# A change to a kernel

A Trainium2 kernel in Tile. Each change is traced through the code before it is run; then its result is given, and at the end why.

## The inputs

From the reference program:

~~~python
D_MODEL = 1024
BATCH = 1
SEQ = 256
DEPTH = 1
CHUNK = 64
Q_BLOCK = 128
EPS = 1e-6
ROPE_THETA = 10000.0
DA_HEADS = 4
DA_HEAD_DIM = 64
DA_V_DIM = 2 * DA_HEAD_DIM
DA_QK_WIDTH = DA_HEADS * 2 * DA_HEAD_DIM
DA_WIDTH = DA_HEADS * DA_V_DIM
HG_HEADS = 4
HG_KEY_DIM = 128
HG_V_DIM = 128
HG_WIDTH = HG_HEADS * HG_KEY_DIM
N_BRANCHES = 2
IN_SPLITS = [DA_QK_WIDTH, DA_QK_WIDTH, DA_WIDTH,
             HG_WIDTH, HG_WIDTH, HG_HEADS * HG_V_DIM, HG_HEADS * HG_V_DIM,
             D_MODEL, D_MODEL]
IN_COLS = sum(IN_SPLITS)
N_EXPERTS = 32
TOP_K = 4
D_EXPERT = D_MODEL
SWIGLU_LIMIT = 7.0
SWIGLU_ALPHA = 1.702
MOE_BLOCK = 256
kernel_name = "hybrid_diffattn_hgrn2_moe_block"
_drawn_inputs = setup_inputs
def setup_inputs(seed: int = 0) -> dict:
    key = jax.random.key(seed)
    ks = jax.random.split(key, 32)
    nrm = lambda k, shape, s: jax.random.normal(k, shape, jnp.float32) * s
    gain = lambda k, shape: 1.0 + 0.05 * jax.random.normal(k, shape, jnp.float32)
    L, D, E = DEPTH, D_MODEL, N_EXPERTS
    return {
        "x": nrm(ks[0], (BATCH, SEQ, D), 1.0),
        "c": nrm(ks[1], (BATCH, D), 1.0),
        "w_mod": nrm(ks[2], (L, D, 6 * D), 0.5 * D ** -0.5),
        "b_mod": nrm(ks[3], (L, 6 * D), 0.02),
        "norm_pre_mix": gain(ks[4], (L, D)),
        "norm_post_mix": gain(ks[5], (L, D)),
        "w_in": nrm(ks[6], (L, D, IN_COLS), D ** -0.5),
        "da_lambda_q1": nrm(ks[7], (L, DA_HEAD_DIM), 0.1),
        "da_lambda_k1": nrm(ks[8], (L, DA_HEAD_DIM), 0.1),
        "da_lambda_q2": nrm(ks[9], (L, DA_HEAD_DIM), 0.1),
        "da_lambda_k2": nrm(ks[10], (L, DA_HEAD_DIM), 0.1),
        "da_subln": gain(ks[11], (L, DA_V_DIM)),
        "hg_lb_logits": nrm(ks[12], (L + 1, HG_WIDTH), 0.1),
        "hg_norm": gain(ks[13], (L, HG_V_DIM)),
        "w_branch_a": nrm(ks[14], (L, DA_WIDTH, D), DA_WIDTH ** -0.5),
        "w_branch_b": nrm(ks[15], (L, HG_HEADS * HG_V_DIM, D), (HG_HEADS * HG_V_DIM) ** -0.5),
        "w_out": nrm(ks[16], (L, D, D), D ** -0.5),
        "norm_pre_ffn": gain(ks[17], (L, D)),
        "norm_post_ffn": gain(ks[18], (L, D)),
        "router_w": nrm(ks[19], (L, D, E), D ** -0.5),
        "router_b": nrm(ks[20], (L, E), 0.01),
        "w_gate_up": nrm(ks[21], (L, E, D, 2 * D_EXPERT), D ** -0.5),
        "b_gate_up": nrm(ks[22], (L, E, 2 * D_EXPERT), 0.02),
        "w_down": nrm(ks[23], (L, E, D_EXPERT, D), D_EXPERT ** -0.5),
        "b_down": nrm(ks[24], (L, E, D), 0.02),
    }
def setup_inputs(seed=0):
    import zlib
    import numpy as np
    out = dict(_drawn_inputs(seed))
    spreads = {}
    factors = {'da_lambda_q1': 2.699,
     'da_lambda_k1': 3.796,
     'da_lambda_q2': 8.0,
     'da_lambda_k2': 7.882,
     'hg_lb_logits': 5.893,
     'norm_post_ffn': 3.997,
     'router_b': 3.634,
     'b_gate_up': 8.0,
     'b_down': 8.0}
    for name, (base, spread) in spreads.items():
        noise = np.random.default_rng([zlib.crc32(name.encode()), seed]).standard_normal(out[name].shape)
        drawn = base * np.exp(spread * noise) if base else spread * noise
        out[name] = __import__('jax').numpy.asarray(drawn.astype(out[name].dtype))
    for name, factor in factors.items():
        out[name] = (out[name] * factor).astype(out[name].dtype)
    return out
~~~

## The kernel

This version passes the check below. Parts that the changes do not touch are left out, as marked.

~~~python
import math
from collections import deque
from contextlib import ExitStack, nullcontext
import numpy as np
import concourse.bass as bass
import concourse.tile as tile
from concourse import mybir
from concourse.masks import make_identity
from concourse._compat import with_exitstack
F32 = mybir.dt.float32
F32R = mybir.dt.float32r
BF16 = mybir.dt.bfloat16
I32 = mybir.dt.int32
AF = mybir.ActivationFunctionType
ALU = mybir.AluOpType
AX = mybir.AxisListType
ET = mybir.EngineType
PSUM = bass.MemoryType.PSUM
P = 128
D = 1024
S = 256
KD = D // P
NT = S // P
NE = 32
TOPK = 4
DFF = 1024
H = 4
EPS = 1e-6
LIMIT = 7.0
ALPHA = 1.702
LAMBDA_INIT = 0.8 - 0.6 * math.exp(0.0)
CH = 64
C = 64
CA = 96
U = 32
EB = 2
BIG = 3.0e38
NA = 16
# ... lines 39 to 44 stand in the diff
    nc = tc.nc
    const = ctx.enter_context(tc.tile_pool(name="const", bufs=1, side="left"))
    arena = ctx.enter_context(tc.tile_pool(name="arena", bufs=1, side="left"))
    small = ctx.enter_context(tc.tile_pool(name="small", bufs=4, side="left"))
    lctx = ExitStack()
    late = lctx.enter_context(tc.tile_pool(name="late", bufs=1, side="right"))
    psa = ctx.enter_context(tc.tile_pool(name="psa", bufs=4, space=PSUM))
    psb = ctx.enter_context(tc.tile_pool(name="psb", bufs=2, space=PSUM))
    psc = ctx.enter_context(tc.tile_pool(name="psc", bufs=2, space=PSUM))
    def bank(pool, *shape):
        t = pool.tile([P, 512], F32, name="bank")
        if not shape:
            return t
        if len(shape) == 2:
            return t[:, : shape[0] * shape[1]].rearrange("p (a b) -> p a b", b=shape[1])
        return t[:, : shape[0]]
    piece = lambda i, dt=F32: (arena if i < NA else mo).tile([P, 2048], dt, name="piece", tag=f"ar{i}", bufs=1)
    held = {}
    def ar(i):
        if i not in held:
            held[i] = piece(i)
        return held[i]
    slots = deque()
    def use(*pieces):
        slots.clear()
        slots.extend(pieces)
    def chunk(src, *shape):
        v = part(spot(), 0, *shape)
        nc.sync.dma_start(v, src)
        return v
    def spot():
        slots.rotate(-1)
        return piece(slots[-1])
    def part(t, off, *shape):
        t = ar(t) if isinstance(t, int) else t
        v = t[:, off : off + int(np.prod(shape))]
        if len(shape) == 2:
            return v.rearrange("p (a b) -> p a b", b=shape[1])
        if len(shape) == 3:
            return v.rearrange("p (a b c) -> p a b c", b=shape[1], c=shape[2])
        return v
    ordered = {}
    def seq(engine, f):
        with tc.issue_after(ordered[engine].ins) if engine in ordered else nullcontext():
            ordered[engine] = f()
    V, A, T, G_ = "vector", "scalar", "tensor", "gpsimd"
    now = lambda engine, f: f()
    parts = deque((11, 12, 13))
    def split(v, n, m, order=False):
        hi = late.tile([P, 2048], F32R, name="hi", bufs=3).rearrange("p (a b) -> p a b", b=m)
        (seq if order else now)(A, lambda: nc.scalar.copy(hi, v))
        lo = piece(parts[0], F32R).rearrange("p (a b) -> p a b", b=m)
        parts.rotate(-1)
        (seq if order else now)(V, lambda: nc.vector.tensor_tensor(lo, v, hi.bitcast(F32), ALU.subtract))
        return hi, lo
    def split_between(v, m, before):
        hi = late.tile([P, 2048], F32R, name="hi", bufs=3).rearrange("p (a b) -> p a b", b=m)
        lo = piece(parts[0], F32R).rearrange("p (a b) -> p a b", b=m)
        parts.rotate(-1)
        for i in range(2):
            before(i)
            h = slice(2 * i, 2 * i + 2)
            seq(A, lambda: nc.scalar.copy(hi[:, h], v[:, h]))
            seq(V, lambda: nc.vector.tensor_tensor(lo[:, h], v[:, h], hi[:, h].bitcast(F32), ALU.subtract))
        return hi, lo
    def mm3(out, lhs, rhs, start, stop):
        (ah, al), (bh, bl) = lhs, rhs
        nc.tensor.matmul(out, ah, bh, start=start, stop=False, skip_group_check=True)
        nc.tensor.matmul(out, ah, bl, start=False, stop=False, skip_group_check=True)
        return nc.tensor.matmul(out, al, bh, start=False, stop=stop, skip_group_check=True)
    rows = lambda ap, r0, n: ap[r0 : r0 + n * P, :].rearrange("(k p) n -> p k n", p=P)
    as_rows = lambda ap: ap.rearrange("(r q) -> r q", q=P)
    one_row = lambda ap: ap.rearrange("(o q) -> o q", o=1)
    x = const.tile([P, NT, D], F32, name="x")
# ... lines 119 to 124 left out
    vec_rows += [(8 * i, 8 * i + 8, n) for i, n in enumerate(("norm_pre_mix", "norm_pre_ffn", "norm_post_mix", "norm_post_ffn"))]
    def mod_loads(h, between=()):
        ws, between = [], list(between)
        for i in range(KD // 2):
            w = part(piece(slots.popleft()), 0, 2, 2, 512)
            for m in range(2):
                nc.sync.dma_start(w[:, m], rows(a["w_mod"], 2 * P * i, 2)[:, :, 512 * (2 * m + h) : 512 * (2 * m + h + 1)])
                for r0, r1, n in between[:2]:
                    nc.sync.dma_start(vec[r0:r1], as_rows(a[n]))
# ... lines 134 to 138 left out
    ident = const.tile([P, P], F32, name="ident")
    make_identity(nc, ident)
    mhalf = const.tile([P, 8], F32, name="mhalf")
    nc.gpsimd.memset(mhalf, -0.5)
# ... lines 143 to 145 left out
    nc.gpsimd.affine_select(out=lower, in_=ones, pattern=[[1, P]], compare_op=ALU.is_gt, fill=0.0,
                            base=0, channel_multiplier=-1)
    iota = const.tile([P, S + CA], F32, name="iota")
    nc.gpsimd.iota(iota, pattern=[[1, S + CA]], base=1, channel_multiplier=0, allow_small_or_imprecise_dtypes=True)
    xn2 = const.tile([P, NT, D], F32, name="xn2")
    acc = const.tile([P, NT, D], F32, name="acc")
    gw2 = const.tile([P, KD], F32, name="gw2")
    s2 = late.tile([P, D], F32, name="s2")
    bgu = const.tile([96, 2 * DFF], BF16, name="bgu")
    sel = const.tile([96, NE], BF16, name="sel")
# ... lines 156 to 159 left out
    posm = const.tile([P, NT, NE], F32, name="posm")
    gates = const.tile([P, NT, NE], F32, name="gates")
    counts = const.tile([1, NE + 1], I32, name="counts")
    homes = {"s0": (0, 0), "s1": (0, 1024), "s3": (1, 0), "s7": (1, 1024), "s4": (7, 0), "s8": (7, 1024),
             "s2": (s2, 0), "sx0": (xn2[:, 0], 0), "sx1": (xn2[:, 1], 0), "s5": (acc[:, 0], 0), "s6": (acc[:, 1], 0)}
    home = lambda n, *shape: part(*homes[n], *shape)
    t4 = lambda n: home(n, H, S)
    turn = {}
    def rot(n, *shape):
        t, off, size, bufs = {"t0": (4, 0, 512, 2), "t1": (4, 1024, 512, 2), "t2": (5, 0, 512, 2), "at": (5, 1024, 256, 2)}[n]
        turn[n] = (turn.get(n, -1) + 1) % bufs
        return part(t, off + size * turn[n], *shape)
    def rstd_of(ss, n, dim):
        v = small.tile([P, 8], F32, name="rs_v")[:, :n]
        r = small.tile([P, 8], F32, name="rs_r")[:, :n]
        nc.vector.tensor_scalar(v, ss, 1.0 / dim, EPS, ALU.mult, ALU.add)
        nc.gpsimd.tensor_tensor(r, v, mhalf[:, :n], ALU.pow)
        return r
    def square_mean(junk, v, ms):
        return nc.scalar.activation(junk, v, AF.Square, scale=D**-0.5, accum_out=ms)
    def rstd_of_halves(ms, order=False):
        v = small.tile([P, 1], F32, name="rh_v")
        r = small.tile([P, 1], F32, name="rh_r")
        (seq if order else now)(V, lambda: nc.vector.scalar_tensor_tensor(v, ms[:, 0:1], EPS, ms[:, 1:2], ALU.add, ALU.add))
        nc.gpsimd.tensor_tensor(r, v, mhalf[:, 0:1], ALU.pow)
        return r
    pt = bank(psb, KD)
    nc.tensor.transpose(pt, crow, ident[0:KD, 0:KD])
    csil = late.tile([P, KD], F32, name="csil")
    first = nc.scalar.activation(csil, pt, AF.Sigmoid)
    nc.vector.tensor_tensor(csil, pt, csil, ALU.mult)
    csx = late.tile([P, KD, 32], F32, name="csx")
    nc.vector.tensor_copy(csx, csil.unsqueeze(2).to_broadcast([P, KD, 32]))
    ssx = late.tile([P, NT], F32, name="ssx")
    with tc.issue_after(first.ins):
        for t in range(NT):
            nc.scalar.activation(part(2, t * D, D), x[:, t], AF.Square, accum_out=ssx[:, t : t + 1])
    rx = rstd_of(ssx, NT, D)
# ... lines 198 to 200 left out
    def mod_part(pm, i, w):
        for j in range(4):
            last = nc.tensor.matmul(pm[32 * j : 32 * j + 32], csx[:, 2 * i + j % 2], w[:, j // 2, j % 2], start=i == 0, stop=i == KD // 2 - 1)
        return last
    def mod_half(h, pm):
        m = late.tile([P, 512], F32, name="modrow")
        seq(A, lambda: nc.scalar.copy(m, pm))
        ptm = bank(psb, 4, P)
        for i in range(4):
            seq(T, lambda: nc.tensor.transpose(ptm[:, i], m[:, i * P : (i + 1) * P], ident))
        src = ptm.rearrange("p i (m k r) -> p k m i r", m=2, k=2)[..., 0]
        of_half = lambda v: v.rearrange("p (m k) -> p m k", m=2)[:, :, 4 * h : 4 * h + 4]
        seq(V, lambda: nc.vector.tensor_tensor(of_half(modc[:, 0:16]), src[:, 0], of_half(b_sh1_sc1), ALU.add))
        seq(V, lambda: nc.vector.tensor_tensor(of_half(modc[:, 0:16]), of_half(modc[:, 0:16]), src[:, 1], ALU.add))
        ks = slice(4 * h, 4 * h + 4)
        seq(V, lambda: nc.vector.scalar_tensor_tensor(sa1[:, ks], sc1[:, ks], 1.0, npm[:, ks], ALU.add, ALU.mult))
    def transposed_cols(src, kp, pool):
        ph = bank(pool, 2, S)
        for k in range(2):
            for t in range(NT):
                nc.tensor.transpose(ph[:, k, t * P : (t + 1) * P], src[:, t, (2 * kp + k) * P : (2 * kp + k + 1) * P], ident)
        return ph
    hTh, hTl = (part(piece(i, F32R), 0, KD, S) for i in (14, 15))
    def normed(kp, ph, engine):
        f = late.tile([P, 512], F32, name="f", bufs=2).rearrange("p (k s) -> p k s", k=2)
        for i in range(2):
            ki = slice(2 * kp + i, 2 * kp + i + 1)
            if engine is A:
                seq(A, lambda: nc.scalar.activation(f[:, i], ph[:, i], AF.Identity, bias=sh1[:, ki], scale=sa1[:, ki]))
# ... lines 230 to 232 left out
    def normed_split(kp, f):
        ks = slice(2 * kp, 2 * kp + 2)
# ... lines 235 to 238 left out
    def win_half(i, kh, order=False):
# ... lines 240 to 242 left out
    def proj(w):
        pp = [bank(psa) for t in range(NT)]
        for kh, (wh, wl) in enumerate(w):
            for t in range(NT):
                ts = slice(t * P, (t + 1) * P)
                for k in range(4):
                    K = 4 * kh + k
                    mm3(pp[t], (hTh[:, K, ts], hTl[:, K, ts]), (wh[:, k], wl[:, k]), K == 0, K == KD - 1)
        return pp
    def proj_T(pp, kh, w, hs=range(H), ks=range(4)):
        wh, wl = w
        for h in hs:
            hs = slice(h * P, (h + 1) * P)
            for k in ks:
                K = 4 * kh + k
                last = mm3(pp[h // 2][:, h % 2], (wh[:, k, hs], wl[:, k, hs]), (hTh[:, K], hTl[:, K]), K == 0 and h % 2 == 0, K == KD - 1)
# ... lines 259 to 262 left out
    pt = bank(psb, P)
# ... lines 264 to 329 left out
    def vec_sum(c0, rest):
        ga = home("s8", D)
        def step(kk):
            w = chunk(rows(a["w_mod"], kk * 2 * P, 2)[:, :, c0 : c0 + D], 2, D)
            for k in range(2):
                c = csil[:, 2 * kk + k : 2 * kk + k + 1]
                if kk + k:
                    nc.vector.scalar_tensor_tensor(ga, w[:, k], c, ga, ALU.mult, ALU.add)
                else:
                    nc.vector.tensor_scalar(ga, w[:, k], c, None, ALU.mult)
        def last():
            if rest is gate1:
                return gate1(ga)
            pc = bank(psb, KD)
# ... lines 344 to 356 left out
    def scale(pc):
# ... lines 358 to 363 left out
    def gate1(ga):
        for n in range(2):
            ns = slice(512 * n, 512 * (n + 1))
# ... lines 367 to 376 left out
        for _ in range(min(n, len(side))):
            side.popleft()()
    def roped(w, dst):
        pp = proj(w)
        for t in range(NT):
            t1, t2 = rot("t0", 8, 2, 32), rot("t1", 8, 2, 32)
            p4 = pp[t].rearrange("p (g z r) -> p g z r", g=8, z=2)
            cs = rope[:, 0, t].rearrange("p (z r) -> p z r", z=2)
# ... lines 385 to 390 left out
            pr = bank(psb, H, P)
# ... lines 392 to 442 left out
    nc.scalar.activation(kt, G, AF.Exp, scale=-1.0)
# ... lines 444 to 450 left out
    for t, pp in enumerate(proj(w)):
# ... lines 452 to 469 left out
    for n in range(3):
        pd = bank(psc, H, P)
        r0 = (n % 2) * CH
# ... lines 473 to 481 left out
    for t, pp in enumerate(proj(win(2))):
# ... lines 483 to 513 left out
    def head_rstd(src):
        sq5 = rot("t1", 512)
        ss = small.tile([P, H], F32, name="ssb")
# ... lines 517 to 525 left out
    for t in range(NT):
        po = bank(psc, H, P)
        for h in range(H):
            hs = slice(h * P, (h + 1) * P)
            nc.tensor.matmul(po[:, h], AT[:, t, h], vi[:, t, hs], start=True, stop=False, skip_group_check=True)
            for n in range(2 * t, 2 * t + 2):
                if n:
                    r0 = (n % 2) * CH
                    nc.tensor.matmul(po[r0 : r0 + CH, h], qt[:, h, n * CH : (n + 1) * CH], St[:, n - 1, h], start=False, stop=True, skip_group_check=True)
        r = head_rstd(po)
        for h in range(H):
            hs = slice(h * P, (h + 1) * P)
# ... lines 538 to 540 left out
        for t, pp in enumerate(proj(win(i))):
# ... lines 542 to 545 left out
    for b in range(NT):
        po = bank(psc, H, P)
        for h in range(H):
# ... lines 549 to 551 left out
            at = rot("at", b + 1, P)
# ... lines 553 to 561 left out
    def transposed_y(src, i, scale):
        dst = piece(i, F32R)
        dh, dl = part(dst, 0, H, S), part(dst, 1024, H, S)
        for t in range(NT):
            ts = slice(t * P, (t + 1) * P)
            pr = bank((psb, psc)[t], H, P)
# ... lines 568 to 587 left out
    for n in range(2):
        ns = slice(512 * n, 512 * (n + 1))
        wb, wa = [split(chunk(rows(a[w], 0, 4)[:, :, ns], 4, 512), 4, 512) for w in ("w_branch_b", "w_branch_a")]
        for t in range(NT):
            ts = slice(t * P, (t + 1) * P)
            for (wh, wl), (yh, yl), sig in ((wb, yT[0], sigb), (wa, yT[1], siga)):
                pp = bank(psa)
                for h in range(H):
                    last = mm3(pp, (yh[:, h, ts], yl[:, h, ts]), (wh[:, h], wl[:, h]), h == 0, h == H - 1)
# ... lines 597 to 605 left out
    for kp in range(KD // 2):
        ph = transposed_cols(mg, kp, psa)
        ks = slice(2 * kp, 2 * kp + 2)
        nc.scalar.copy(mTh[:, ks], ph)
        nc.vector.tensor_tensor(mTl[:, ks], ph, mTh[:, ks].bitcast(F32), ALU.subtract)
    py = [[bank(psa) for n in range(2)] for t in range(NT)]
# ... lines 612 to 614 left out
    def w_out_half(n):
        ns = slice(512 * n, 512 * (n + 1))
        wo = [split(chunk(rows(a["w_out"], 512 * kh, 4)[:, :, ns], 4, 512), 4, 512) for kh in range(2)]
        def times(t, ks):
            ts = slice(t * P, (t + 1) * P)
            for K in ks:
                wh, wl = wo[K // 4]
                last = mm3(py[t][n], (mTh[:, K, ts], mTl[:, K, ts]), (wh[:, K % 4], wl[:, K % 4]), K == 0, K == KD - 1)
            return last
        return times
    def square(t, n):
        return square_mean(junk(), py[t][n], my[:, t, n : n + 1])
    def gated(t, n):
        return nc.vector.tensor_tensor(py[t][n], py[t][n], gw1[:, 512 * n : 512 * (n + 1)], ALU.mult)
    rwm = late.tile([P, KD, NE], F32, name="rwm")
    lg, top = const.tile([P, NT, NE], F32, name="lg"), const.tile([P, NT, 8], F32, name="top")
    mask = const.tile([P, NT, NE], F32, name="mask")
    hT2 = [acc[:, t].rearrange("p (k s) -> p k s", k=KD) for t in range(NT)]
    def router_weights():
        nc.vector.tensor_tensor(rwm, rw, sa2.unsqueeze(2).to_broadcast([P, KD, NE]), ALU.mult)
        pl = bank(psb, NE)
        for k in range(KD):
            nc.tensor.matmul(pl, sh2[:, k : k + 1].to_broadcast([P, P]), rw[:, k], start=k == 0, stop=k == KD - 1)
        nc.vector.tensor_tensor(rb, pl, rb, ALU.add)
    def residual(t, n, r):
        ns = slice(512 * n, 512 * (n + 1))
        seq(V, lambda: nc.vector.scalar_tensor_tensor(x[:, t, ns], py[t][n], r, x[:, t, ns], ALU.mult, ALU.add))
        seq(A, lambda: square_mean(junk(), x[:, t, ns], mx[:, t, n : n + 1]))
    def rstd(ms):
        r = small.tile([P, 1], F32, name="rh_r")
        v = small.tile([P, 1], F32, name="rh_v")
        seq(V, lambda: nc.vector.scalar_tensor_tensor(v, ms[:, 0:1], EPS, ms[:, 1:2], ALU.add, ALU.add))
        nc.gpsimd.tensor_tensor(r, v, mhalf[:, 0:1], ALU.pow)
        return r
    def transposed_x(t, n):
        ph = bank(psc, 4, P)
        for k in range(4):
            seq(T, lambda: nc.tensor.transpose(ph[:, k], x[:, t, (4 * n + k) * P : (4 * n + k + 1) * P], ident))
        return ph
    def logits(t, between=lambda k: None):
        pl = bank(psb, NE)
# ... lines 656 to 659 left out
    def largest(t, pl, r2):
        seq(V, lambda: nc.vector.scalar_tensor_tensor(lg[:, t], pl, r2, rb, ALU.mult, ALU.add))
        seq(V, lambda: nc.vector.max(top[:, t], lg[:, t]))
        seq(V, lambda: nc.vector.memset(top[:, t, TOPK:8], BIG))
        rep = late.tile([P, NE], F32, name="rep", bufs=2)
        seq(V, lambda: nc.vector.match_replace(rep, top[:, t], lg[:, t], -BIG))
        seq(V, lambda: nc.vector.tensor_tensor(mask[:, t], rep, lg[:, t], ALU.not_equal))
    def slots_of(t):
        pr = bank(psb, NE)
        if t:
            nc.tensor.matmul(pr, ones, mask[:, 0], start=True, stop=False)
        seq(T, lambda: nc.tensor.matmul(pr, lower, mask[:, t], start=t == 0, stop=True))
        return pr
# ... lines 673 to 680 left out
    seq(A, lambda: square(0, 1))
    seq(V, lambda: gated(0, 1))
# ... lines 683 to 687 left out
    seq(A, lambda: nc.scalar.copy(hT2[0][:, 0:4], ph[0]))
    seq(V, lambda: nc.vector.tensor_copy(hT2[0][:, 4:8], ph[1]))
    r20 = rstd(mx[:, 0])
    seq(T, lambda: times(1, range(6, KD)))
    seq(A, lambda: square(1, 1))
    r = rstd(my[:, 1])
    seq(V, lambda: gated(1, 1))
# ... lines 695 to 698 left out
    seq(V, lambda: nc.vector.tensor_copy(hT2[1][:, 0:4], ph[0]))
    seq(A, lambda: nc.scalar.copy(hT2[1][:, 4:8], ph[1]))
    r21 = rstd(mx[:, 1])
    largest(0, pl0, r20)
    for t, r2 in enumerate((r20, r21)):
        seq(A, lambda: nc.scalar.activation(xn2[:, t], x[:, t], AF.Copy, scale=r2))
    pr0 = []
    pl1 = logits(1, lambda k: pr0.append(slots_of(0)) if k == 6 else None)
    put = lambda t, pr: seq(V, lambda: nc.vector.scalar_tensor_tensor(posm[:, t], pr, 1.0, mask[:, t], ALU.add, ALU.mult))
# ... lines 708 to 710 left out
    prc = bank(psb, NE)
    for t in range(NT):
        seq(T, lambda: nc.tensor.matmul(prc, ones, mask[:, t], start=t == 0, stop=t == NT - 1))
    def count():
        seq(V, lambda: nc.vector.tensor_copy(counts[:, 0:NE], prc[0:1]))
        seq(V, lambda: nc.vector.tensor_reduce(counts[:, NE : NE + 1], prc[0:1], AX.X, ALU.max))
    def softmax():
        for t in range(NT):
            nv = small.tile([P, 1], F32, name="nv")
            nc.vector.tensor_scalar(nv, top[:, t, 0:1], -1.0, None, ALU.mult)
            ex = small.tile([P, NE], F32, name="ex", bufs=2)
            nc.scalar.activation(ex, lg[:, t], AF.Exp, bias=nv)
            nc.vector.tensor_tensor(ex, ex, mask[:, t], ALU.mult)
            gs = small.tile([P, 1], F32, name="gs")
            nc.vector.tensor_reduce(gs, ex, AX.X, ALU.add)
            nc.vector.reciprocal(gs, gs)
            nc.vector.tensor_scalar(gates[:, t], ex, gs, None, ALU.mult)
    for i, t in enumerate((14, 15, 11, 12, 13, 7)):
        slots.insert(2 + i, t)
    lctx.close()
    mo = ctx.enter_context(tc.tile_pool(name="mo", bufs=2, side="right", reuse_waits="tile"))
    for i in range(NM):
        slots.insert(8 + i, NA + i)
    nc.gpsimd.memset(acc, 0.0)
    def down_bias():
        p = spot()[0:NE]
        bdn, gT = part(p, 0, D), part(p, D, S)
        nc.sync.dma_start(bdn, a["b_down"])
        def turn():
            pg = bank(psc, S)
            for t in range(NT):
                last = nc.tensor.transpose(pg[0:NE, t * P : (t + 1) * P], gates[:, t], ident)
            nc.scalar.copy(gT, pg[0:NE])
            return last
        def add(t, n):
            ns = slice(512 * n, 512 * (n + 1))
            pc = bank(psc)
            last = nc.tensor.matmul(pc, gT[:, t * P : (t + 1) * P], bdn[:, ns], start=True, stop=True)
            nc.vector.tensor_tensor(acc[:, t, ns], acc[:, t, ns], pc, ALU.add)
            return last
        return [turn] + [lambda t=t, n=n: add(t, n) for t in range(NT) for n in range(2)]
    def slot_is(oh, t, e0, ne, s0, n):
        return nc.vector.tensor_tensor(oh, iota[:, None, s0 : s0 + n].to_broadcast([P, ne, n]),
                                       posm[:, t, e0 : e0 + ne].unsqueeze(2).to_broadcast([P, ne, n]), ALU.is_equal)
    def onehot(e0, ne, s0, n):
        oh = mo.tile([P, NT, EB, CA], F32, name="oh")
        oh = oh.rearrange("p t e c -> p t (e c)")[:, :, : ne * n].rearrange("p t (e c) -> p t e c", c=n)
        for t in range(NT):
            slot_is(oh[:, t], t, e0, ne, s0, n)
        return oh.rearrange("p t e c -> p t (e c)")
    def gathered(ph, xg, kp, cs):
        k = 2 * kp
        nc.scalar.activation(xg[:, k, cs], ph[:, 0], AF.Identity, bias=sh2[:, k : k + 1], scale=sa2[:, k : k + 1])
        nc.vector.tensor_scalar(xg[:, k + 1, cs], ph[:, 1], sa2[:, k + 1 : k + 2], sh2[:, k + 1 : k + 2], ALU.mult, ALU.add)
    def gather(oh, xg, kp, c0=0, c1=None, pool=psc):
        cs = slice(c0, c1 or oh.shape[2])
        ph = bank(pool, 2, cs.stop - c0)
        for j in range(2):
            k = 2 * kp + j
            for t in range(NT):
                last = nc.tensor.matmul(ph[:, j], xn2[:, t, k * P : (k + 1) * P], oh[:, t, cs], start=t == 0, stop=t == NT - 1)
        gathered(ph, xg, kp, cs)
        return last
    def gather_batch(e0):
        xg = mo.tile([P, KD, EB * CA], F32, name="xg")
        oh = onehot(e0, EB, 0, CA)
        return xg, [lambda kp=kp: gather(oh, xg, kp) for kp in range(KD // 2)]
    def swiglu(g, u, s):
        nc.vector.tensor_scalar(g, g, LIMIT, None, ALU.min)
        nc.scalar.activation(s, g, AF.Sigmoid, scale=ALPHA)
        nc.vector.tensor_scalar(u, u, LIMIT, -LIMIT, ALU.min, ALU.max)
        nc.vector.tensor_tensor(s, g, s, ALU.mult)
        nc.vector.scalar_tensor_tensor(s, u, 1.0, s, ALU.add, ALU.mult)
        return s
    quarter = lambda v, q: v.rearrange("p (h q c) -> p h q c", h=2, q=4)[:, :, q]
    halves = lambda v: v.rearrange("p (h c) -> p h c", h=2)
    def bias(e, out, m, of):
        nc.tensor.matmul(out, sel[:, e : e + 1].to_broadcast([96, m]), of, start=True, stop=False, skip_group_check=True)
    def gate_up_64(e, pg, pu, xg, wg, ks):
        places = [(pg, 0), (pg, C), (pu, 0), (pu, C)]
        if ks[0] == 0:
            for q, (pp, r) in enumerate(places):
                bias(e, pp[r : r + C], C, bgu[:, 512 * q : 512 * (q + 1)])
        for k in ks:
            for q, (pp, r) in enumerate(places):
                nc.tensor.matmul(pp[r : r + C], xg[:, k, :C], wg[k][:, 0, 512 * q : 512 * (q + 1)],
                                 start=False, stop=k == KD - 1, skip_group_check=True)
    def gate_up_32(e, po, xg, wg, ks, s0):
        if ks[0] == 0:
            for q in range(4):
                bias(e, halves(po[U * q : U * q + U]), U, quarter(bgu, q))
        for k in ks:
# ... lines 803 to 814 stand in the diff
            for n in range(2):
                nc.tensor.matmul(py[C * n : C * n + C], at[:, j, C * half : C * half + C], wd[kk // 2][:, kk % 2, 512 * n : 512 * (n + 1)],
                                 start=kk == 0, stop=kk == KD - 1, skip_group_check=True)
    def down_32(at, wd, py):
        for kk in range(KD):
            q, j = divmod(kk, 2)
            for c in range(4):
                nc.tensor.matmul(py[U * c : U * c + U, 0:256], at[:, j, U * q : U * q + U], wd[kk // 2][:, kk % 2, 256 * c : 256 * (c + 1)],
                                 start=kk == 0, stop=kk == KD - 1, skip_group_check=True)
    def weigh(gd, i, t, s0):
        nc.vector.tensor_scalar(gd, iota[:, None, s0 : s0 + gd.shape[2]].to_broadcast(list(gd.shape)), posm[:, t, i : i + 1], gates[:, t, i : i + 1],
                                ALU.is_equal, ALU.mult)
    def weights(e, gd, s0, n):
        for t in range(NT):
            weigh(gd[:, t].rearrange("p (z c) -> p z c", c=n), e, t, s0)
    def turned(gd, gt, pt):
        for t in range(NT):
            nc.tensor.transpose(pt[:, t * P : (t + 1) * P], gd[:, t], ident)
        nc.scalar.copy(gt, pt[:, :S])
    def combine(gt, y, n):
        pcs = [bank((psc, psb)[c // 2], NT, 256) for c in range(4)]
        order = range(4) if n == U else (0, 2, 1, 3)
        for t in range(NT):
            for c in order:
                r, w = (U * c, 0) if n == U else (C * (c // 2), 256 * (c % 2))
                nc.tensor.matmul(pcs[c][:, t], gt[r : r + n, t * P : (t + 1) * P], y[r : r + n, w : w + 256], start=True, stop=True)
# ... lines 841 to 882 stand in the diff
        for t in range(NT):
            gv = gd[:, t * P : (t + 1) * P]
            weigh(gv.unsqueeze(1), e, t, s0)
# ... lines 886 to 909 stand in the diff
        seq(V, lambda: slot_is(oh[:, t], t, 0, EB, 0, CA))
    count()
    oh = oh.rearrange("p t e c -> p t (e c)")
    ph = [bank((psc, psb)[kp % 2], 2, CA) for kp in range(KD // 2)]
    for t in range(NT):
        for k in range(KD):
            seq(T, lambda: nc.tensor.matmul(ph[k // 2][:, k % 2], xn2[:, t, k * P : (k + 1) * P], oh[:, t, 0:CA], start=t == k % 2 == 0,
                                            stop=t == NT - 1, skip_group_check=True))
    for kp in range(KD // 2):
        gathered(ph[kp], xg, kp, slice(0, CA))
    first = [lambda kp=kp: gather(oh, xg, kp, CA) for kp in range(KD // 2)]
    softmax()
    def load(e):
        engines = [ET.PE, ET.Activation, ET.DVE]
        ins, (cnt,) = nc.values_load_multi_w_load_instructions(counts[0:1, e : e + 1], engines=engines, min_val=0, max_val=S,
                                                               skip_runtime_bounds_check_because="a sum of 256 zeros and ones")
        for i in ins:
            tc.keep_in_program_order(i)
        return cnt
    turns = []
    def step(ins):
        if turns:
            tc.add_manual_dep(ins, turns[-1].name, NOSYNC, reason="order")
        turns.append(ins)
    def in_turn(f):
        here = nc.cur_bb.bb.instructions
        n = len(here)
        out = f()
        for i in list(here)[n:]:
# ... lines 939 to 980 stand in the diff
        if e == NE - 1:
            fin = [[bank(psc), bank(psc)], [bank(psa), bank(psa)]]
            def before(t, n):
                return nc.tensor.matmul(fin[t][n], ident, acc[:, t, 512 * n : 512 * (n + 1)], start=True, stop=False, skip_group_check=True)
            fill = [lambda t=t, n=n: before(t, n) for t in range(NT) for n in range(2)]
        for g in fill:
# ... lines 987 to 1008 stand in the diff
            xg = xgn
    def mean(t):
        sq = mo.tile([P, 512], BF16, name="fsq", tag="oh")
        ss = small.tile([P, 2], F32, name="fss")
        for n in range(2):
            square_mean(sq, fin[t][n], ss[:, n : n + 1])
            seq(V, lambda: nc.vector.tensor_tensor(acc[:, t, 512 * n : 512 * (n + 1)], fin[t][n], w2[:, n], ALU.mult))
            yield
        yield rstd_of_halves(ss, True)
    def finish(t, n, r):
        ns = slice(512 * n, 512 * (n + 1))
        seq(V, lambda: nc.vector.scalar_tensor_tensor(x[:, t, ns], acc[:, t, ns], r, x[:, t, ns], ALU.mult, ALU.add))
        nc.sync.dma_start(out[t * P : (t + 1) * P, ns], x[:, t, ns])
    m0, m1 = mean(0), mean(1)
    next(m0), next(m0)
    r0 = next(m0)
    next(m1)
    finish(0, 0, r0)
    next(m1)
    r1 = next(m1)
    finish(0, 1, r0)
    finish(1, 0, r1)
    finish(1, 1, r1)
def _rope_tables():
    pos = np.arange(S, dtype=np.float32)
    inv = np.float32(10000.0) ** (-np.arange(0, 64, 2, dtype=np.float32) / np.float32(64))
    ang = (pos[:, None] * inv[None, :].astype(np.float32)).astype(np.float32)
    cos, sin = np.cos(ang).astype(np.float32), np.sin(ang).astype(np.float32)
    return np.concatenate([cos, cos], axis=1), np.concatenate([-sin, sin], axis=1)
_SHAPES = {
    "x": (S, D), "c": (D,), "w_mod": (D, 6 * D), "b_mod": (6 * D,), "norm_pre_mix": (D,), "norm_post_mix": (D,),
    "w_in": (D, 5632), "da_lambda_q1": (64,), "da_lambda_k1": (64,), "da_lambda_q2": (64,), "da_lambda_k2": (64,),
    "da_subln": (128,), "hg_lb_logits": (D,), "hg_norm": (128,), "w_branch_a": (512, D), "w_branch_b": (512, D),
    "w_out": (D, D), "norm_pre_ffn": (D,), "norm_post_ffn": (D,), "router_w": (D, NE), "router_b": (NE,),
    "w_gate_up": (NE, D, 2 * DFF), "b_gate_up": (NE, 2 * DFF), "w_down": (NE, DFF, D), "b_down": (NE, D),
}
def kernel(**inputs):
    import concourse.bacc as _bacc
    import concourse.tile as _tile
    from concourse.bass_utils import run_bass_kernel_spmd as _run
    nc = _bacc.Bacc("TRN2", target_bir_lowering=False, num_devices=1)
    arrays, args = {}, {}
    host = {n: np.ascontiguousarray(inputs[n]).reshape(s) for n, s in _SHAPES.items()}
    host["rope_cos"], host["rope_sin"] = _rope_tables()
    for n, v in host.items():
        arrays[f"in_{n}_dram"] = v
        args[n] = nc.dram_tensor(f"in_{n}_dram", v.shape, mybir.dt.from_np(v.dtype), kind="ExternalInput").ap()
    out = nc.dram_tensor("out_0_dram", (S, D), F32, kind="ExternalOutput").ap()
    with _tile.TileContext(nc) as tc:
        kernel_body(tc, args, out)
    r = _run(nc, [arrays], core_ids=[0])
    return r.results[0]["out_0_dram"].reshape(1, S, D)
~~~

## The check

Each version is built for the chip and then run in the instruction-level simulator with its race detector on. The run must end, and the outputs must be finite and agree with the reference within bounds. A version can fail by a data race, a semaphore race, a deadlock, NaN or inf, wrong values, a read of memory that it has not written, or a refusal by the build. The simulator fills memory that was never written with NaN and refuses most reads of bytes that still belong to an earlier tile. Tile gives a tile its slot at its first write; tiles of one tag take their slots in the order in which the code first writes them, while other ready work may be reordered; a deadlock over slots is found when the kernel is built.

## Change 1, to the kernel above

~~~diff
--- before.py
+++ after.py
@@ -39,6 +39,7 @@
 NM = 2
 LASTS = 27
 NOSYNC = mybir.DependencyInfo(mybir.DependencyClass.NoSync, mybir.DependencyReason.DATA)
+SYNC = mybir.DependencyInfo(mybir.DependencyClass.Sync, mybir.DependencyReason.DATA)
 NEG = float(np.finfo(np.float32).min)
 @with_exitstack
 def kernel_body(ctx, tc, a, out):
@@ -803,12 +804,13 @@
             for q in range(4):
                 nc.tensor.matmul(halves(po[U * q : U * q + U]), xg[:, k, s0 : s0 + U], quarter(wg[k][:, 0], q),
                                  start=False, stop=k == KD - 1, skip_group_check=True)
-    def transposed(act, at, n, pt=None):
-        pt = bank(psb, n, P) if pt is None else pt
-        for j in range(n):
-            nc.tensor.transpose(pt[:, j], act[:, j * P : (j + 1) * P], ident)
-        for h in range(2):
-            (nc.vector.tensor_copy if h else nc.scalar.copy)(at[:, h * n // 2 : (h + 1) * n // 2], pt[:, h * n // 2 : (h + 1) * n // 2])
+    def transposed(act, at, n, other=None):
+        m = n // 2
+        for i, pt in enumerate((bank(psb), bank(psc) if other is None else other)):
+            pt = pt[:, : m * P].rearrange("p (a b) -> p a b", b=P)
+            for j in range(m):
+                nc.tensor.transpose(pt[:, j], act[:, (m * i + j) * P : (m * i + j + 1) * P], ident)
+            (nc.vector.tensor_copy if i else nc.scalar.copy)(at[:, m * i : m * i + m], pt)
     def down_64(at, wd, py):
         for kk in range(KD):
             half, j = divmod(kk, 4)
@@ -841,42 +843,51 @@
         for c in order:
             cs = slice(256 * c, 256 * (c + 1))
             nc.vector.tensor_tensor(acc[:, :, cs], acc[:, :, cs], pcs[c], ALU.add)
-    def combine_into(fin, gt, y):
-        for t in range(NT):
-            for h in range(2):
-                hs = slice(C * h, C * h + C)
-                nc.tensor.matmul(fin[t][h], gt[hs, t * P : (t + 1) * P], y[hs], start=False, stop=True, skip_group_check=True)
+    def combine_into(fin, gt, y, n):
+        if n == C:
+            for t in range(NT):
+                for h in range(2):
+                    hs = slice(C * h, C * h + C)
+                    nc.tensor.matmul(fin[t][h], gt[hs, t * P : (t + 1) * P], y[hs], start=False, stop=True, skip_group_check=True)
+            return
+        before = None
+        for turn in range(2):
+            for t in range(NT):
+                for h in range(2):
+                    c = 2 * h + (t + turn) % 2
+                    rs, cs = slice(U * c, U * c + U), slice(256 * (c % 2), 256 * (c % 2) + 256)
+                    last = nc.tensor.matmul(fin[t][h][:, cs], gt[rs, t * P : (t + 1) * P], y[rs, 0:256], start=False, stop=True, skip_group_check=True)
+                    if turn:
+                        tc.add_manual_dep(last.ins, before, SYNC, reason="one row group at a time in a bank")
+            before = last.ins.name
     def out_of(at, wd, n, y, gd, gt, fin, pt):
-        apart = fin is not None and n == U
-        if apart:
-            nc.vector.memset(y, 0.0)
         py = bank(psb)
         turned(gd, gt, bank(psc) if pt is None else pt)
         (down_64 if n == C else down_32)(at, wd, py)
-        if apart:
-            for c in range(4):
-                rs, cs = slice(U * c, U * c + U), slice(256 * (c % 2), 256 * (c % 2) + 256)
-                (nc.vector.tensor_copy if c % 2 else nc.scalar.copy)(y[rs, cs], py[rs, 0:256])
-        else:
-            w = 512 if n == C else 256
-            nc.scalar.copy(y[:, : w // 2], py[:, : w // 2])
-            nc.vector.tensor_copy(y[:, w // 2 : w], py[:, w // 2 : w])
-        combine(gt, y, n) if fin is None else combine_into(fin, gt, y)
-    def rest_of(e, s0, fin, pp):
-        xr = mo.tile([P, KD, EB * CA], F32, name="xg")
+        w = 512 if n == C else 256
+        nc.scalar.copy(y[:, :w], py[:, :w])
+        combine(gt, y, n) if fin is None else combine_into(fin, gt, y, n)
+    def rest_of(e, s0, xr, spare):
+        ring = deque(spare[1:])
+        def half(w, kh, n):
+            ring.rotate(-1)
+            v = part(piece(ring[-1]), 0, 4, 512)
+            nc.sync.dma_start(v, rows(a[w][e], 512 * kh, 4)[:, :, 512 * n : 512 * (n + 1)])
+            return v
         oh = onehot(e, 1, s0, P)
         for kp in range(KD // 2):
             gather(oh, xr, kp, pool=psb)
-        wg = [chunk(rows(a["w_gate_up"][e], P * k, 1), 1, 2 * DFF) for k in range(KD)]
-        wd = [chunk(rows(a["w_down"][e], 2 * P * i, 2), 2, D) for i in range(4)]
-        p = spot()
+        p = piece(spare[0])
         at, gt, s = part(p, 0, 2, 4, P), part(p, 2 * 4 * P, S), part(p, 2 * 4 * P + S, 512)
         for h in range(2):
+            pp = [bank(psa) for i in range(2)]
             for i in range(2):
-                ns = slice(1024 * i + 512 * h, 1024 * i + 512 * h + 512)
-                nc.tensor.matmul(pp[i], sel[:, e : e + 1].to_broadcast([96, P]), bgu[:, ns], start=True, stop=False)
-                for k in range(KD):
-                    nc.tensor.matmul(pp[i], xr[:, k, :P], wg[k][:, 0, ns], start=False, stop=k == KD - 1)
+                n = 2 * i + h
+                nc.tensor.matmul(pp[i], sel[:, e : e + 1].to_broadcast([96, P]), bgu[:, 512 * n : 512 * (n + 1)], start=True, stop=False)
+                for kh in range(2):
+                    w = half("w_gate_up", kh, n)
+                    for k in range(4):
+                        nc.tensor.matmul(pp[i], xr[:, 4 * kh + k, :P], w[:, k], start=False, stop=kh == 1 and k == 3)
             transposed(swiglu(*pp, s), at[:, h], 4)
         gd = mo.tile([P, 512], F32, name="y", bufs=1)
         pt = bank(psb, S)
@@ -886,24 +897,29 @@
             nc.tensor.transpose(pt[:, t * P : (t + 1) * P], gv, ident)
         nc.scalar.copy(gt, pt)
         for n in range(2):
-            ns = slice(512 * n, 512 * (n + 1))
             py = bank(psb)
-            for kk in range(KD):
-                nc.tensor.matmul(py, at[:, kk // 4, kk % 4], wd[kk // 2][:, kk % 2, ns], start=kk == 0, stop=kk == KD - 1)
+            for kh in range(2):
+                w = half("w_down", kh, n)
+                for j in range(4):
+                    nc.tensor.matmul(py, at[:, kh, j], w[:, j], start=kh == 0 and j == 0, stop=kh == 1 and j == 3)
             nc.scalar.copy(s, py)
             for t in range(NT):
-                nc.tensor.matmul(fin[t][n], gt[:, t * P : (t + 1) * P], s, start=False, stop=True, skip_group_check=True)
-    def rare(fin, spare):
-        for _ in range(4):
-            slots.pop()
+                pc = bank(psc)
+                nc.tensor.matmul(pc, gt[:, t * P : (t + 1) * P], s, start=True, stop=True)
+                ns = slice(512 * n, 512 * (n + 1))
+                nc.vector.tensor_tensor(acc[:, t, ns], acc[:, t, ns], pc, ALU.add)
+    def rare(spare):
         engines = [ET.PE, ET.Activation, ET.DVE, ET.SP]
-        with tc.If(nc.values_load(counts[0:1, NE : NE + 1], engines=engines, min_val=0, max_val=S) > CA):
+        of = lambda i: nc.values_load(counts[0:1, i : i + 1], engines=engines, min_val=0, max_val=S)
+        xr = mo.tile([P, KD, EB * CA], F32, name="xg")
+        with tc.If(of(NE) > CA) as some:
             for e in range(NE):
-                cnt = nc.values_load(counts[0:1, e : e + 1], engines=engines, min_val=0, max_val=S)
+                cnt = of(e)
                 with tc.If(cnt > CA):
-                    rest_of(e, CA, fin, spare)
+                    rest_of(e, CA, xr, spare)
                     with tc.If(cnt > CA + P):
-                        rest_of(e, CA + P, fin, spare)
+                        rest_of(e, CA + P, xr, spare)
+        return some
     xg = mo.tile([P, KD, EB * CA], F32, name="xg")
     oh = mo.tile([P, NT, EB, CA], F32, name="oh")
     for t in range(NT):
@@ -939,42 +955,48 @@
             if i.engine == ET.PE:
                 step(i)
         return out
+    down_loads = lambda e: [chunk(rows(a["w_down"][e], 2 * P * i, 2), 2, D) for i in range(4)]
     after = load(0)
-    fin = pt = None
+    fin = pt = other = None
     for e in range(NE):
         j = e % EB
         cnt = after
         wg = [chunk(rows(a["w_gate_up"][e], P * k, 1), 1, 2 * DFF) for k in range(KD)]
+        if e == NE - 1:
+            wd = down_loads(e)
+            step(rare(list(slots)[: len(slots) - KD - 4]).cond_inst)
         if e == LASTS:
-            w2 = part(piece(slots.popleft()), 0, 2, 512)
+            w2 = mo.tile([P, 2, 512], F32, name="w2", bufs=1)
             for n, pr in enumerate(rows_of(gw2, psc)):
                 nc.scalar.copy(w2[:, n], pr)
         if j == 0:
             xgn, todo = gather_batch(e + EB) if e + EB < NE else (None, [])
-            fill = (first if e == 0 else []) + todo[:2]
+            fill = first if e == 0 else todo[:2]
         elif e < NE - 1:
-            fill = todo[2:] + (down_bias() if e == LASTS else [])
+            fill = todo[0 if e == 1 else 2 :] + (down_bias() if e == LASTS else [])
         xe = xg[:, :, j * CA : (j + 1) * CA]
         pg, pu, po = bank(psa), bank(psa), bank(psa)
         act = mo.tile([P, 512], F32, name="s", bufs=1)
         so = mo.tile([P, 256], F32, name="so", bufs=1)
         gd = mo.tile([P, NT, P], F32, name="gd", bufs=1)
         gdo = mo.tile([P, NT, P], F32, name="gdo", bufs=1)
-        for ks in (range(4), range(4, KD)):
+        bounds = (0, 1, 2, 4, 6, KD) if e == 0 else (0, 4, KD)
+        for ks in (range(k0, k1) for k0, k1 in zip(bounds, bounds[1:])):
+            last = ks[-1] == KD - 1
             with tc.If(cnt > U) as many:
                 gate_up_64(e, pg, pu, xe, wg, ks)
-                if ks[0]:
+                if last:
                     swiglu(pg, pu, act)
                     weights(e, gd, 0, C)
             with many.Else():
                 gate_up_32(e, pg, xe, wg, ks, 0)
-                if ks[0]:
+                if last:
                     swiglu(pg[:, :256], pg[:, 256:], act[:, :256])
                     weights(e, gd, 0, U)
             step(many.cond_inst)
             with tc.If(cnt > C) as more:
                 gate_up_32(e, po, xe, wg, ks, C)
-                if ks[0]:
+                if last:
                     swiglu(po[:, :256], po[:, 256:], so)
                     weights(e, gdo, C, U)
             step(more.cond_inst)
@@ -987,22 +1009,20 @@
             in_turn(g)
         if e < NE - 1:
             after = in_turn(lambda: load(e + 1))
-        wd = [chunk(rows(a["w_down"][e], 2 * P * i, 2), 2, D) for i in range(4)]
-        if e == NE - 1:
-            spare = [bank(psa), bank(psa)]
-            rare(fin, spare)
-            pt = spare[0]
+            wd = down_loads(e)
+        else:
+            pt, other = bank(psa), bank(psa)
         at = mo.tile([P, 4, P], F32, name="actT", bufs=1)
         y, gt = mo.tile([P, 512], F32, name="y", bufs=1), mo.tile([P, S], F32, name="gt", bufs=1)
         with tc.If(cnt > U) as many:
-            transposed(act, at, 4)
+            transposed(act, at, 4, other)
             out_of(at, wd, C, y, gd, gt, fin, pt)
         with many.Else():
-            transposed(act[:, :256], at[:, 0:2], 2)
+            transposed(act[:, :256], at[:, 0:2], 2, other)
             out_of(at[:, 0:2], wd, U, y, gd, gt, fin, pt)
         step(many.cond_inst)
         with tc.If(cnt > C) as more:
-            transposed(so, at[:, 0:2], 2)
+            transposed(so, at[:, 0:2], 2, other)
             out_of(at[:, 0:2], wd, U, y, gdo, gt, fin, pt)
         step(more.cond_inst)
         if j == EB - 1:
~~~

### Trace

1. Hunks in order.
- `SYNC` constant added.
- `transposed`: two banks (psb, and psc or `other`), one copy each.
- `combine_into`: new n == U path, 32-row tiles into `fin[t][h][:, cs]` with SYNC edges.
- `out_of`: memset dropped, one ScalarE copy of `py`.
- `rest_of`: `xr` passed in, weights through `ring` pieces, `pp` from psa inside, result added to `acc` through psc.
- `rare`: `xr` (tag xg) allocated outside the `If`, no `slots.pop()`.
- Main loop: for e = 31 `wd` loads and `rare` move to the top; `w2` moves to `mo`; `fill` changes at e = 0, 1; five k ranges at e = 0; `pt, other` from psa.

2. `transposed`. n = 4: m = 2, bank 0 takes act columns 0:256 into `at[:, 0:2]`, bank 1 columns 256:512 into `at[:, 2:4]`. n = 2: m = 1, columns 0:128 and 128:256. Values match the old layout. ScalarE and VectorE now read different banks. Both tiles are requested together; psb and psc have 2 slots, and for e < 31 no `fin` is live. Then `py` (psb) and the `turned` bank (psc) can take the second slot of each pool; `combine` takes psc, psb, psc, psb after `gt` and `y` are copied out, which frees them.

3. PSUM count at e = 31, second half. `fin` holds psc 2 and psa 2. `other` keeps `transposed` off psc, `pt` keeps `turned` off psc. psa: pg, pu, po, fin[1][0], fin[1][1], pt, other. pg, pu, po are released after their `swiglu` in the If blocks, which do not need `fin`. Live at the end: fin[1] ×2, pt, other = 4 = bufs. That equals the old count, where `spare` took two. psb: transposed bank plus `py` = 2.

4. `combine_into`, n = U. `down_32` leaves `py[32c:32c+32, 0:256]` = output columns 256c..256c+255; `y[:, :256]` copies all 128 rows, all written. Order: turn 0: t0 h0 c0, t0 h1 c2, t1 h0 c1, t1 h1 c3; turn 1: c1, c3, c0, c2. Each (t, h) gets both c = 2h and 2h+1, at columns 256·(c%2). Within a turn the four matmuls hit four banks. Across turns, different row tiles hit one bank, which the Trainium skill, "PSUM — Partial Sum Buffer", forbids at the same time; each turn-1 matmul has a SYNC edge to the last turn-0 matmul, and that page says matmuls complete in program order. `gt[rs]` is the slot weights repeated in each 32-row group, as `weights` reshapes `(z c)` with c = 32. Bits were set by the `start=True` identity matmul over 512 columns, so these add. Are the identity matmul and a second block's writes ordered? The first is a full-array matmul in another block behind long data chains through `y`; the second block's matmuls wait for the new `y` copy, which waits for the earlier readers of `y`. `before = last.ins.name` matches the argument order of `step`.

5. `rare` placement and `acc`. `rest_of` now adds to `acc`; `before(t, n)` reads `acc` later in program order in the same trip, so the additions reach `fin`. PSUM inside: `pp` two psa, psb, psc, all before `fin` and pg exist in program order.

6. `spare`. At e = 31, 8 + 4 chunks rotate 12 pieces to the tail; `spare` is the head, `len(slots) - 12` entries. The ring length comes in part from a `use` call that is left out. The old code popped one slot for `w2` and 4 in `rare`, then needed 13 live pieces in `rest_of` while the 4 `wd` pieces stayed held: at least 18 slots, and NA + NM = 18 is the ceiling only if all pieces are in the ring. So `spare` has about 6: p plus a ring of 5. Each `half` tile is read by four matmuls before the ring returns to its tag; 12 loads per call, no cycle.

7. `xr`. Tag xg, bufs 2. At e = 28 `xgn` (experts 30, 31) is created; at e = 30 `xgn` is None; the tile for 28/29 is released after expert 29. `xr` takes that slot, while the 30/31 tile stays for `xe`. Two live, fits. `xr` is written only inside nested Ifs, and read after `gather` writes `xr[:, k, 0:128]` for all 8 k. Tiles written first inside an If and allocated outside already occur (`act`, `gd`). `iota[s0:s0+128]` ends at 96+128+128 = 352 = S + CA.

8. Tiles inside `rare`: "y" (bufs 1), "oh", pieces. Expert 30's y is created earlier and released after its blocks. Could `rare` be placed before expert 30's last blocks and hold something? `step(...cond_inst)` chains it after expert 30's `more` on PE. `counts` loads for SP are as before.

9. `fill`. e = 0: `first` only, reading the initial `oh` and writing `xg[:, :, 96:192]` before expert 1 uses it. `gather_batch(2)` still builds its `oh` at e = 0 (second oh slot). e = 1: all four gathers; `j == 0` is false so `todo` persists. `xgn` is complete before `xg = xgn`. At e = 27: `todo[2:]` plus `down_bias`, as before.

10. `bounds` at e = 0: ranges {0}, {1}, {2,3}, {4,5}, {6,7}. Bias only at `ks[0] == 0`; epilogue only at `ks[-1] == 7`. For other e, (0..3), (4..7), unchanged.

11. Slot ring with `w2` removed: one more piece circulates from e = 27. At e = 31 twelve pieces are live plus spare; tags of wg and wd are disjoint from `spare`. The `down_bias` piece at e = 27 is released after its adds.

12. Space. `w2` is 2·512·4 = 4096 B per partition, new in `mo`. `mo`: pieces 16384, oh 2×1536, xg 2×6144, s 2048, so 1024, gd 1024, gdo 1024, actT 2048, y 2048, gt 1024 = 41984; with w2 46080. Left: arena 131072; const x, xn2, acc 24576, bgu 4096, ident 512, iota 1408, four 256 B tiles 1024, small others; about 31.5 KiB. Sum 131072 + 32250 + 46080 ≈ 209400 against about 212992. Left-out const tiles and some of `small` are not printed, so the margin of roughly 3.5 KiB cannot be closed. `late` earlier held hi 24576, s2 4096, f 4096, modrow 2048, csx, rwm 2048 and unprinted ones, about 37 KiB or more, which does not prove the room. The old code putting `w2` in a ring piece suggests tight space. Whether bgu-sized tiles, `rw` (1 KiB), `rb`, `sel` sit in const is partly unseen.

13. Weighing. No certain race, deadlock or value fault follows from the printed lines. The riskiest new access is the row-tile writes into `fin`, closed by the `add_manual_dep(..., SYNC)` line. The open risk is SBUF space for `w2`, then a builder objection to `xr` or the slot cycle around `rare`. The forecast is a pass with moderate confidence.

Verdict before the run: it passes the check (chance of passing: 57 in 100).

### Result

The version failed with a data race.

~~~text
PsumBankConflict: PSUM bank conflict (core 0): PE WRITE(bank_24116) and the earlier PE WRITE(bank_24116) both use PSUM bank 7, partitions 0-31, and nothing orders them: the earlier instruction is PE instruction #4136 and engine PE is only synchronized with PE instructions through #4135. PSUM collision: two Tensor Engine matmuls from different row tiles (stationary operands at SBUF partitions 0 and 32, tiling mode 32x128) write the same PSUM bank quadrant (partitions 0-127 and 0-127) without ordering. The PE array runs different row tiles of one tiling mode concurrently; on trn2 this is NRT error 1004 (PSUM_COLLISION) at 4 or more fp32 columns per matmul and silently wrong sums at 1-2 columns.
Prior Instruction I-24204 :  PE Matmult wait:S[Activation_49]>=1156 out=[dt.float32@bank_24116_set:[[512, 128], [1, 256]]] in=[dt.float32@y_24127_set:[[512, 32], [1, 256]], dt.float32@gt_24128_set:[[256, 32], [1, 128]]] start_tensor_calc=False stop_tensor_calc=True tile_size=(32, 128) tile_position=(0, 0) 
Current Instruction I-24208 :  PE Matmult out=[dt.float32@bank_24116_set+256:[[512, 128], [1, 256]]] in=[dt.float32@y_24127_set+16384:[[512, 32], [1, 256]], dt.float32@gt_24128_set+8192:[[256, 32], [1, 128]]] start_tensor_calc=False stop_tensor_calc=True tile_size=(32, 128) tile_position=(32, 0) 
~~~

## Trying a fix

The message names two matmuls of `combine_into` for n == U. I-24204 writes columns 0:256 of bank_24116 from partitions 0-31; I-24208 writes from column 256 on, from partitions 32-63. They are (t, h) = (0, 0), c = 0 and c = 1; numbers 24205 to 24207 likely are the other turn-0 matmuls. The change's `add_manual_dep(last.ins, before, SYNC, ...)` should order the turns, yet I-24208 carries no wait: the edge joins two TensorE instructions and left only queue order, which does not keep row tiles apart. A repair needs a completion wait through another engine, per bank. A VectorE read across columns 255:257 of each `fin[t][h]` must follow its turn-0 write and precede its turn-1 write. `combine` gives each row group its own bank, so it needs nothing.

~~~diff
--- before.py
+++ after.py
@@ -40,5 +40,4 @@
 LASTS = 27
 NOSYNC = mybir.DependencyInfo(mybir.DependencyClass.NoSync, mybir.DependencyReason.DATA)
-SYNC = mybir.DependencyInfo(mybir.DependencyClass.Sync, mybir.DependencyReason.DATA)
 NEG = float(np.finfo(np.float32).min)
 @with_exitstack
@@ -851,5 +850,4 @@
                     nc.tensor.matmul(fin[t][h], gt[hs, t * P : (t + 1) * P], y[hs], start=False, stop=True, skip_group_check=True)
             return
-        before = None
         for turn in range(2):
             for t in range(NT):
@@ -857,8 +855,10 @@
                     c = 2 * h + (t + turn) % 2
                     rs, cs = slice(U * c, U * c + U), slice(256 * (c % 2), 256 * (c % 2) + 256)
-                    last = nc.tensor.matmul(fin[t][h][:, cs], gt[rs, t * P : (t + 1) * P], y[rs, 0:256], start=False, stop=True, skip_group_check=True)
-                    if turn:
-                        tc.add_manual_dep(last.ins, before, SYNC, reason="one row group at a time in a bank")
-            before = last.ins.name
+                    nc.tensor.matmul(fin[t][h][:, cs], gt[rs, t * P : (t + 1) * P], y[rs, 0:256], start=False, stop=True, skip_group_check=True)
+            if turn == 0:
+                for t in range(NT):
+                    for h in range(2):
+                        o = 256 + 2 * (2 * t + h)
+                        nc.vector.tensor_copy(y[:, o : o + 2], fin[t][h][:, 255:257])
     def out_of(at, wd, n, y, gd, gt, fin, pt):
         py = bank(psb)
~~~

Each read overlaps both column halves, so the bank's turn-1 matmul must wait for VectorE, which waited for turn 0, whatever the order of the banks. The copies land in `y` columns 256:264, which the n == U path leaves unused, so no tile or space is added. Both columns were written by the identity matmul. The remaining risks are an objection to reading an open accumulation group, though `po` is already read that way, and a fault hidden behind this one. Chance of passing: 85 in 100.

The patched version passed the check.

The run confirms that the bank conflict is gone, and the check found no other fault behind it; the patched version was not run on a chip. The sentence before the run that a repair needs a wait through another engine was too strict: keeping one row tile per bank, as the kernel did before the change, needs no wait between the turns. The patch cures the fault: each bank's turn-1 matmul waits for a VectorE read that follows its turn-0 write. It adds four small copies to each call of `combine_into` with n == U. The layout without the memset stays. No single hunk was tested alone.

## Why change 1 failed

The rule comes from the Trainium skill, "PSUM — Partial Sum Buffer", and the message repeats it: different row tiles must not write one bank at the same time, and software must keep them apart.

The original `combine_into` wrote `fin[t][h]` only from `hs = slice(C * h, C * h + C)`, one row tile per bank. The memset and the copies of `py` into `y` made that possible for n == U.

The same page reports error 1004 on trn2 from 4 fp32 columns per matmul, and these write 256. The hazard therefore applies to a chip; whether this pair overlaps there was not run.

The trace in hindsight. Step 4 found the place and the rule, then closed it wrongly: "each turn-1 matmul has a SYNC edge to the last turn-0 matmul, and that page says matmuls complete in program order." It assumed, unchecked, that the edge yields a semaphore wait. Completion order does not prevent overlap: the Trainium skill, "TensorE: Matmul & The Clock Gate", shows row tiles starting about 4 ns apart.

What the rule asks is that no bank is written by two row tiles at once. One row tile per bank meets it, as in the original `combine_into` or in `combine` with `pcs[c]`; so does a wait for the completion of the first write, which the patched version gets through VectorE. The close rested on builder behaviour that no printed line shows.

Step 2 gave the order of the banks in `combine` without its condition: psc, psb, psc, psb is the order of their first writes for n == C, and for n == U it is psc, psc, psb, psb. Each pool has two slots and gives two banks either way, so this had no part in the failure.

Step 13 repeated the error with "closed by the `add_manual_dep(..., SYNC)` line". Its other risks, space for `w2`, an objection to `xr` and a slot cycle around `rare`, were not faults: the failing version built, and the patched version, which keeps those lines, passed.

To carry over. When a change makes matmuls with operands at different start partitions write one PSUM tile, list the row tiles per bank. Do not count a manual dependency between two TensorE instructions as a wait unless a wait is shown.
